# A change to a kernel

A Trainium2 kernel in Tile for eight cores. Each change is traced through the code before it is run; then its result is given, and at the end why.

## The inputs

From the reference program:

~~~python
D_MODEL = 1024
BATCH = 1
SEQ = 256
DEPTH = 1
N_Q_HEADS = 8
N_KV_HEADS = 4
GQA_GROUP = N_Q_HEADS // N_KV_HEADS
HEAD_DIM = 128
WINDOW = 128
BLOCK = 128
N_HALO = -(-WINDOW // BLOCK)
NEG_INF = -1e30
CONV_CH = D_MODEL
CONV_WIDTH = 31
CONV_PAD = (CONV_WIDTH - 1) // 2
CONV_IN_W = 2 * CONV_CH
Q_W = N_Q_HEADS * HEAD_DIM
KV_W = N_KV_HEADS * HEAD_DIM
GATE_W = 2 * D_MODEL
Q_OFF = CONV_IN_W
K_OFF = Q_OFF + Q_W
V_OFF = K_OFF + KV_W
G_OFF = V_OFF + KV_W
IN_WIDTH = G_OFF + GATE_W
N_GROUPS = 4
EXPERTS_PER_GROUP = 8
N_EXPERTS = N_GROUPS * EXPERTS_PER_GROUP
TOP_K = 2
EXPERT_HIDDEN = D_MODEL // 4
LN_EPS = 1e-5
DEEPNORM_ALPHA = (2.0 * DEPTH) ** 0.25
DEEPNORM_BETA = (8.0 * DEPTH) ** -0.25
kernel_name = "hybrid_conv_swa_hmoe_encoder"
_drawn_inputs = setup_float32
def setup_float32(seed: int = 0) -> dict:
    key = jax.random.key(0)
    ks = jax.random.split(key, 24)
    L, D = DEPTH, D_MODEL
    f32 = jnp.float32
    def nrm(k, shape, scale):
        return jax.random.normal(k, shape, f32) * scale
    x = nrm(ks[0], (BATCH, SEQ, D), 1.0)
    w_in = nrm(ks[1], (L, D, IN_WIDTH), D ** -0.5)
    w_in = w_in.at[:, :, V_OFF:V_OFF + KV_W].multiply(DEEPNORM_BETA)
    return {
        "x": x,
        "w_in": w_in,
        "b_gate": nrm(ks[2], (L, GATE_W), 0.02),
        "w_dw": nrm(ks[3], (L, CONV_WIDTH, CONV_CH), CONV_WIDTH ** -0.5),
        "b_dw": nrm(ks[4], (L, CONV_CH), 0.02),
        "conv_ln_g": 1.0 + nrm(ks[5], (L, CONV_CH), 0.02),
        "conv_ln_b": nrm(ks[6], (L, CONV_CH), 0.02),
        "w_conv_proj": nrm(ks[7], (L, CONV_CH, D), CONV_CH ** -0.5),
        "attn_sink": nrm(ks[8], (L, N_Q_HEADS), 0.5),
        "w_attn_proj": nrm(ks[9], (L, Q_W, D), Q_W ** -0.5),
        "w_out": nrm(ks[10], (L, D, D), D ** -0.5 * DEEPNORM_BETA),
        "ln1_g": 1.0 + nrm(ks[11], (L, D), 0.02),
        "ln1_b": nrm(ks[12], (L, D), 0.02),
        "w_router_group": nrm(ks[13], (L, D, N_GROUPS), D ** -0.5),
        "b_router_group": nrm(ks[14], (L, N_GROUPS), 0.01),
        "w_router_expert": nrm(ks[15], (L, D, N_EXPERTS), D ** -0.5),
        "b_router_expert": nrm(ks[16], (L, N_EXPERTS), 0.01),
        "w_gate_up": nrm(ks[17], (L, N_EXPERTS, D, 2 * EXPERT_HIDDEN), D ** -0.5),
        "w_down": nrm(ks[18], (L, N_EXPERTS, EXPERT_HIDDEN, D), EXPERT_HIDDEN ** -0.5 * DEEPNORM_BETA),
        "ln2_g": 1.0 + nrm(ks[19], (L, D), 0.02),
        "ln2_b": nrm(ks[20], (L, D), 0.02),
    }
def setup_float32(seed=0):
    import zlib
    import numpy as np
    out = dict(_drawn_inputs(seed))
    spreads = {}
    factors = {'b_gate': 8.0,
     'b_dw': 7.782,
     'conv_ln_g': 8.0,
     'conv_ln_b': 8.0,
     'attn_sink': 42.046,
     'b_router_group': 5.963,
     'b_router_expert': 17.347,
     'ln2_g': 8.122,
     'ln2_b': 8.38}
    for name, (base, spread) in spreads.items():
        noise = np.random.default_rng([zlib.crc32(name.encode()), seed]).standard_normal(out[name].shape)
        drawn = base * np.exp(spread * noise) if base else spread * noise
        out[name] = __import__('jax').numpy.asarray(drawn.astype(out[name].dtype))
    for name, factor in factors.items():
        out[name] = (out[name] * factor).astype(out[name].dtype)
    return out
def setup_inputs():
    return {k: jnp.asarray(v).astype(jnp.bfloat16) for k, v in setup_float32(0).items()}
~~~

## The kernel

This version passes the check below. Parts that the changes do not touch are left out, as marked.

~~~python
import numpy as np
import concourse.bass as bass
from concourse import mybir
BF = mybir.dt.bfloat16
HF = mybir.dt.float16
F32 = mybir.dt.float32
I32 = mybir.dt.int32
ACT = mybir.ActivationFunctionType
ALU = mybir.AluOpType
AX = mybir.AxisListType
ET = mybir.EngineType
ALL8 = ("core_a", "core_b", "hbm")
ALPHA = 2.0 ** 0.25
EPS = 1e-5
GROUPS = [list(range(8))]
CAP = 64
def input_shard_spec():
    return {
        "w_dw": (None, None, ALL8),
        "b_dw": (None, ALL8),
        "w_conv_proj": (None, None, ALL8),
        "w_attn_proj": (None, None, ALL8),
        "w_out": (None, ALL8, None),
        "attn_sink": (None, ALL8),
        "w_router_group": (None, ALL8, None),
        "w_router_expert": (None, ALL8, None),
    }
def kernel(tc, ins, outs):
    nc = tc.nc
    pid = nc.sync.partition_id()
    slopes = np.repeat((2.0 ** -np.arange(1, 9, dtype=np.float32))[:, None], 128, axis=1)
    slope_tab = nc.inline_tensor(np.ascontiguousarray(slopes.astype(np.float32)))
    w_in = ins["w_in"][0].rearrange("(k p) n -> p k n", p=128)
    def after(inst, dep):
        tc.add_manual_dep(
            inst.ins, dep.ins.name,
            mybir.DependencyInfo(mybir.DependencyClass.Sync, mybir.DependencyReason.DATA),
            reason="keep the DMA queues free for the exchange",
        )
    with (
        tc.tile_pool(name="sb", bufs=1) as sb,
        tc.tile_pool(name="wk", bufs=3) as wk,
        tc.tile_pool(name="ov", bufs=1) as ov,
        tc.tile_pool(name="ps", bufs=4, space=bass.MemoryType.PSUM) as ps,
        tc.tile_pool(name="psb", bufs=1, space=bass.MemoryType.PSUM) as psb,
    ):
        def S(shape, dt, name):
            return sb.tile(shape, dt, name=name)
        def G(shape, dt, name):
            return ps.tile(shape, dt, name=name, tag="g")
        def B4(i, shape, dt, name):
            return psb.tile(shape, dt, name=name, tag=f"b{i}")
# ... lines 53 to 57 left out
        x1t = [S([128, 8, 128], HF, f"x1t{b}") for b in range(2)]
        wr = S([128, 8, 36], BF, "wr")
        mk = S([128, 2, 4], BF, "mk")
        cw = S([128, 2, 4], F32, "cw")
        m_rx = [S([128, 2, 4, 128], HF, f"m_rx{i}") for i in range(2)]
        f_all = [S([128, 4, 128], BF, f"f_all{i}") for i in range(4)]
        shared = [h_rx, st_rx, s_all, o_all, *y_rx, *x1t, wr, mk, cw, *m_rx, *f_all]
        with (
            tc.collective(replica_groups=GROUPS, shared_outs=[t[:] for t in shared], sems=16) as cc,
            tc.manual_schedule(engines={ET.PE, ET.DVE, ET.Activation, ET.Pool, ET.SP}),
        ):
            (sem_h, sem_st, sem_s, sem_o, sem_y0, sem_y1, sem_x, sem_k, sem_c, sem_m0, sem_m1, sem_w, *sem_f) = cc.sems
            def bcast(dst, src, sem, **kw):
                n = cc.remote_dma_broadcast_einops(dst, src, remote_sem=sem, **kw)
                return n, cc.last_trigger
            x_sb = S([128, 2, 1024], BF, "x_sb")
            nc.sync.dma_start(out=x_sb[:, 0, :], in_=ins["x"][0, 0:128, :])
            nc.scalar.dma_start(out=x_sb[:, 1, :], in_=ins["x"][0, 128:256, :])
            V = S([16, 256], BF, "V")
            nc.vector.memset(V[:], 0.0)
            onesf = S([128, 512], BF, "onesf")
            nc.vector.memset(onesf[:], 1.0)
            nc.scalar.dma_start(
                out=V[:].rearrange("p (a c) -> p a c", c=64)[:, 0:4:3, :],
                in_=ins["w_dw"][0, 0:31:2, :].rearrange("p (a c) -> p a c", c=64))
            nc.scalar.dma_start(out=V[0:15, 64:192], in_=ins["w_dw"][0, 1:31:2, :])
            def wslice(off, name, parts=1, dep=None):
                t = S([128, 8, 128], BF, name)
                w = 8 // parts
                for i in range(parts):
                    d = nc.sync.dma_start(out=t[:, i * w:(i + 1) * w, :], in_=w_in[:, i * w:(i + 1) * w, bass.ds(off, 128)])
                    if dep is not None and i == 0:
                        after(d, dep)
                return t
            w_g = wslice(pid * 128 + 1024, "w_g", 2)
            w_a = wslice(pid * 128, "w_a", 2)
            bdr = S([1, 128], BF, "bdr")
            nc.sync.dma_start(out=bdr[:], in_=ins["b_dw"][:, :])
            kvo = (pid // 2) * 128
            w_q = wslice(pid * 128 + 2048, "w_q")
            slope = S([128, 1], F32, "slope")
            nc.sync.dma_start(out=slope[:], in_=slope_tab[bass.ds(pid, 1), :].rearrange("a p -> p a"))
            sink_b = S([128, 1], BF, "sink_b")
            nc.sync.dma_start(out=sink_b[:], in_=ins["attn_sink"][0].partition_broadcast(128))
            w_k = wslice(kvo + 3072, "w_k")
            gbc = S([8, 6, 128], BF, "gbc")
            gb = S([128, 6, 128], BF, "gb")
            def load_affine(i0, i1):
                for i in range(i0, i1):
                    nme = ["conv_ln_g", "conv_ln_b", "ln1_g", "ln1_b", "ln2_g", "ln2_b"][i]
                    nc.sync.dma_start(out=gbc[:, i, :], in_=ins[nme][0].rearrange("(j c) -> j c", c=128))
            load_affine(0, 2)
            w_v = wslice(kvo + 3584, "w_v")
            load_affine(2, 6)
            wrs = S([128, 36], BF, "wrs")
            nc.sync.dma_start(out=wrs[:, 0:4], in_=ins["w_router_group"][0])
            nc.sync.dma_start(out=wrs[:, 4:36], in_=ins["w_router_expert"][0])
            vecs = S([2, 128], BF, "vecs")
            nc.sync.dma_start(out=vecs[:], in_=ins["b_gate"][0].rearrange("(k c p) -> k c p", k=2, p=128)[:, bass.ds(pid, 1), :])
            dist = S([128, 2, 256], F32, "dist")
            nc.gpsimd.iota(dist[:], pattern=[[-128, 2], [1, 256]], base=0, channel_multiplier=-1, allow_small_or_imprecise_dtypes=True)
            ident = S([128, 128], BF, "ident")
            nc.gpsimd.affine_select(out=ident[:], in_=onesf[:, 0:128], pattern=[[1, 128]], compare_op=ALU.is_equal, fill=0.0, base=0, channel_multiplier=-1)
            qi = S([128, 128], I32, "qi")
            nc.gpsimd.iota(qi[:], pattern=[[1, 128]], base=128, channel_multiplier=-1)
            tri = S([128, 128], BF, "tri")
            nc.gpsimd.affine_select(out=tri[:], in_=onesf[:, 0:128], pattern=[[1, 128]], compare_op=ALU.is_gt, fill=0.0, base=0, channel_multiplier=-1)
            slot = S([128, 256 - CAP], F32, "slot")
            nc.gpsimd.iota(slot[:], pattern=[[1, 256 - CAP]], base=0, channel_multiplier=0, allow_small_or_imprecise_dtypes=True)
            sj0 = S([8, 128], BF, "sj0")
            nc.gpsimd.affine_select(out=sj0[:], in_=onesf[0:8, 0:128], pattern=[[1, 128]], compare_op=ALU.is_ge, fill=0.0, base=0, channel_multiplier=-16)
            sj = S([8, 128], BF, "sj")
            nc.gpsimd.affine_select(out=sj[:], in_=sj0[:], pattern=[[-1, 128]], compare_op=ALU.is_ge, fill=0.0, base=15, channel_multiplier=16)
            mhalf = S([128, 2], F32, "mhalf")
            nc.gpsimd.memset(mhalf[:], -0.5)
# ... lines 133 to 135 left out
            HP = S([128, 2, 288], HF, "HP")
            nc.vector.memset(HP[:], 0.0)
            nc.vector.scalar_tensor_tensor(out=dist[:], in0=dist[:], scalar=-1.0, in1=dist[:], op0=ALU.mult, op1=ALU.max)
            far = S([128, 2, 256], F32, "far")
# ... lines 140 to 143 left out
            for i in range(3):
                nc.tensor.matmul(warm[:], lhsT=onesf[:, 0:128], rhs=onesf[:], start=True, stop=True)
            PAD = 0
            for i in range(PAD):
                nc.tensor.matmul(warm[:, 0:4], lhsT=onesf[:, 0:128], rhs=onesf[:, 0:4], start=True, stop=True)
            xT = S([128, 8, 256], BF, "xT")
            tps = []
            for b in range(2):
# ... lines 152 to 154 left out
                for i in range(2):
# ... lines 156 to 158 left out
                    else:
                        nc.scalar.copy(o, tp[i][:])
            vps = G([128, 2, 16], BF, "vps")
            for h in range(2):
# ... lines 163 to 165 left out
            DG = [S([128, 16, 64], BF, f"DG{h}") for h in range(2)]
            def diag(eng, h, a, b):
                eng.tensor_tensor(
                    out=DG[h][:, a:b, :], in0=id2[:].unsqueeze(1).to_broadcast([128, b - a, 64]),
                    in1=vT[:, h, a:b].unsqueeze(2).to_broadcast([128, b - a, 64]), op=ALU.mult)
            diag(nc.vector, 0, 0, 16)
            diag(nc.gpsimd, 1, 8, 16)
            diag(nc.vector, 1, 0, 8)
            def proj(w, name):
                p = G([128, 256], F32, name)
                for k in range(8):
                    nc.tensor.matmul(p[:], lhsT=w[:, k, :], rhs=xT[:, k, :], start=(k == 0), stop=(k == 7))
                return p
            gp = proj(w_g, "gp")
            th = S([128, 256], F32, "th")
            nc.scalar.activation(th[:], gp[:], ACT.Tanh, scale=0.5)
            ap_ = proj(w_a, "ap")
            bdp = B4(2, [128, 128], F32, "bdp")
            nc.tensor.matmul(bdp[:], lhsT=onesf[0:1, 0:128], rhs=bdr[:], start=True, stop=True)
            for h in range(2):
                r = slice(64 * h, 64 * h + 64)
                nc.vector.scalar_tensor_tensor(out=HP[r, h, 15:271], in0=th[r, :], scalar=1.0, in1=ap_[r, :], op0=ALU.add, op1=ALU.mult)
                q = slice(64 - 64 * h, 128 - 64 * h)
                nc.vector.tensor_copy(HP[q, h, 14:270], HP[r, h, 15:271])
            cp = [B4(b, [128, 2, 64], F32, f"cp{b}") for b in range(2)]
            for h in range(2):
                for b in range(2):
                    for p in range(16):
                        nc.tensor.matmul(cp[b][:, h, :], lhsT=HP[:, h, bass.DynSlice(2 * p + b, 128, step=2)], rhs=DG[h][:, p, :],
                                         start=(h == 0 and p == 0), stop=(p == 15), skip_group_check=True)
            bdw = S([128, 128], BF, "bdw")
            nc.scalar.copy(bdw[:], bdp[:])
            nslope = S([128, 1], F32, "nslope")
            nc.vector.tensor_scalar(out=nslope[:], in0=slope[:], scalar1=-(128.0 ** 0.5), scalar2=None, op0=ALU.mult)
            bias = S([128, 2, 256], F32, "bias")
            nc.vector.scalar_tensor_tensor(out=bias[:], in0=dist[:], scalar=nslope[:, 0:1], in1=far[:], op0=ALU.mult, op1=ALU.add)
            sink = S([128, 1], F32, "sink")
            nc.vector.tensor_copy(sink[:], sink_b[:])
            identh = S([128, 128], HF, "identh")
            nc.gpsimd.tensor_copy(identh[:], ident[:])
            q1 = S([128, 128], I32, "q1")
            nc.vector.tensor_scalar(out=q1[:], in0=qi[:], scalar1=15, scalar2=None, op0=ALU.bitwise_and)
            Qm = S([128, 128], F32, "Qm")
            nc.vector.tensor_scalar(out=Qm[:], in0=q1[:], scalar1=0, scalar2=1.0 / 1024, op0=ALU.is_equal, op1=ALU.mult)
            h_tx = S([128, 2, 128], HF, "h_tx")
            st_tx = S([128, 4], F32, "st_tx")
            jk = S([128, 128], F32, "jk")
            for b in range(2):
                h_near = nc.vector.scalar_tensor_tensor(
                    out=h_tx[:, b, :], in0=cp[b][:].rearrange("p h c -> p (h c)"), scalar=1.0, in1=bdw[:],
                    op0=ALU.mult, op1=ALU.add, accum_out=st_tx[:, b:b + 1])
                nc.scalar.activation(jk[:], h_tx[:, b, :], ACT.Square, accum_out=st_tx[:, 2 + b:3 + b])
            n, h_sent = bcast(h_rx[:].rearrange("p b c -> p (b c)"), h_tx[:].rearrange("p b c -> p (b c)"), sem_h, rearrange="R (S q) f -> S (R q) f")
            cc.wait_inc(sem_h, n, acquire=[h_rx[:]])
            n, _ = bcast(st_rx[:], st_tx[:], sem_st, rearrange="R (S q) f -> S (R q) f")
            cc.wait_inc(sem_st, n, acquire=[st_rx[:]])
            n, _ = bcast(wr[:], wrs[:], sem_w, repeat="R p n -> S p R n")
            cc.wait_inc(sem_w, n, acquire=[wr[:]])
            def whole(n, name, pat, dep=None):
                t = S([128, 8, 128], BF, name)
                d = nc.sync.dma_start(out=t[:], in_=ins[n][0].rearrange(pat, k=8))
                if dep is not None:
                    after(d, dep)
                return t
            w_ga = wslice(pid * 128 + 5120, "w_ga", dep=h_near)
            w_gc = wslice(pid * 128 + 4096, "w_gc")
            wcp = whole("w_conv_proj", "wcp", "(k p) n -> p k n")
            wo = S([128, 1024], BF, "wo")
            nc.sync.dma_start(out=wo[:], in_=ins["w_out"][0])
            qp = proj(w_q, "qp")
            qT = S([128, 256], HF, "qT")
            nc.scalar.copy(qT[:], qp[:])
            def affine(i):
                gbp = B4(2 + i, [128, 3, 128], F32, f"gbp{i}")
                nc.tensor.matmul(gbp[:].rearrange("p i c -> p (i c)"), lhsT=sj[:], rhs=gbc[:, 3 * i:3 * i + 3, :].rearrange("p i c -> p (i c)"), start=True, stop=True)
                nc.scalar.copy(gb[:, 3 * i:3 * i + 3, :], gbp[:])
            affine(0)
            def ln_stats(stats, nm_, pool_pow=False):
                sp_ = G([128, 4], F32, nm_ + "sp")
                nc.tensor.matmul(sp_[:], lhsT=Qm[:], rhs=stats, start=True, stop=True)
                sv = S([128, 4], F32, nm_ + "sv")
                nc.vector.tensor_add(sv[:], sp_[:], eps4[:])
                mu = sv[:, 0:2]
                va = S([128, 2], F32, nm_ + "va")
                nc.vector.scalar_tensor_tensor(out=va[:], in0=mu, scalar=-1.0, in1=mu, op0=ALU.mult, op1=ALU.mult)
                rs = S([128, 2], F32, nm_ + "rs")
                if pool_pow:
                    vb = S([128, 2], F32, nm_ + "vb")
                    nc.vector.tensor_add(vb[:], va[:], sv[:, 2:4])
                    nc.gpsimd.tensor_tensor(out=rs[:], in0=vb[:], in1=mhalf[:], op=ALU.pow)
                else:
                    for b in range(2):
                        nc.scalar.activation(rs[:, b:b + 1], sv[:, 2 + b:3 + b], ACT.Sqrt, bias=va[:, b:b + 1])
                return mu, rs
            def ln_center(z, mu, gi, nm_, sd=None):
                zc = S([128, 2, 128], F32, nm_ + "zc")
                for b in range(2):
                    nc.vector.scalar_tensor_tensor(out=zc[:, b, :], in0=z[b], scalar=mu[:, b:b + 1], in1=gb[:, gi, :], op0=ALU.subtract, op1=ALU.mult)
                if sd is not None:
                    nc.vector.reciprocal(sd[:], sd[:])
                return zc
            def ln_out(zc, rs, gi, out_ap, b):
                return nc.vector.scalar_tensor_tensor(out=out_ap, in0=zc[:, b, :], scalar=rs[:, b:b + 1], in1=gb[:, gi + 1, :], op0=ALU.mult, op1=ALU.add)
            kp = G([128, 256], F32, "kp")
            for k in range(3):
                nc.tensor.matmul(kp[:], lhsT=w_k[:, k, :], rhs=xT[:, k, :], start=(k == 0), stop=False)
            mu, rs = ln_stats(st_rx[:], "cl", True)
            for k in range(3, 8):
                nc.tensor.matmul(kp[:], lhsT=w_k[:, k, :], rhs=xT[:, k, :], start=False, stop=(k == 7))
            kT = S([128, 256], HF, "kT")
            nc.scalar.copy(kT[:], kp[:])
            zc = ln_center([h_rx[:, b, :] for b in range(2)], mu, 0, "cl")
            sp = G([128, 2, 256], F32, "sp")
            for b in range(2):
                nc.tensor.matmul(sp[:, b, :], lhsT=qT[:, b * 128:(b + 1) * 128], rhs=kT[:], start=True, stop=True)
            vp = G([128, 2, 128], F32, "vp")
            for b in range(2):
# ... lines 283 to 291 left out
            dg = S([128, 2, 128], HF, "dg")
            def scores(b):
                nc.vector.tensor_tensor_reduce(out=sc[:, b, :], in0=sp[:, b, :], in1=bias[:, b, :], scale=128.0 ** -0.5, scalar=sink[:, 0:1], op0=ALU.add, op1=ALU.max, accum_out=mx[:, b:b + 1])
                nc.vector.tensor_scalar(out=nm[:, b:b + 1], in0=mx[:, b:b + 1], scalar1=-1.0, scalar2=None, op0=ALU.mult)
            ga = proj(w_ga, "ga")
            rd = [S([128, 1], F32, f"rd{b}") for b in range(2)]
            def probs(b):
                nc.scalar.activation(pe[:, b, :], sc[:, b, :], ACT.Exp, bias=nm[:, b:b + 1], accum_out=den[:, b:b + 1])
                nc.scalar.activation(es[:, b:b + 1], nm[:, b:b + 1], ACT.Exp, bias=sink[:, 0:1])
            def normalizer(b):
                nc.vector.tensor_add(rd[b][:], den[:, b:b + 1], es[:, b:b + 1])
                nc.vector.reciprocal(rd[b][:], rd[b][:])
                nc.vector.tensor_scalar(out=dg[:, b, :], in0=identh[:], scalar1=rd[b][:, 0:1], scalar2=None, op0=ALU.mult)
# ... lines 305 to 310 left out
                ln_out(zc, rs, 0, hn[:, b, :], b)
                nc.scalar.activation(ht[:, b, :], hn[:, b, :], ACT.Tanh, scale=0.5)
            scores(1)
            stp = G([128, 2, 128], HF, "stp")
            s_tx = S([128, 8, 16, 2], HF, "s_tx")
            for b in range(2):
                nc.vector.scalar_tensor_tensor(out=s2[:, b, :], in0=ht[:, b, :], scalar=1.0, in1=hn[:, b, :], op0=ALU.add, op1=ALU.mult)
                nc.tensor.transpose(stp[:, b, :], s2[:, b, :], identh[:])
            probs(1)
            normalizer(0)
            s_near = nc.vector.tensor_scalar(
                out=s_tx[:].rearrange("c j q b -> c b j q"), in0=stp[:].rearrange("c b (j q) -> c b j q", q=16),
                scalar1=0.5, scalar2=None, op0=ALU.mult)
            n, s_sent = bcast(s_all[:], s_tx[:].rearrange("c j q b -> c j (q b)"), sem_s, repeat="R p k t -> S p R k t")
            cc.wait_inc(sem_s, n, acquire=[s_all[:]])
            wap = whole("w_attn_proj", "wap", "(p k) n -> p k n", s_near)
            normalizer(1)
            nc.scalar.copy(v_sb[:], vp[:])
            tpp = [G([128, 256], F32, f"tpp{j}") for j in range(2)]
            gc = proj(w_gc, "gc")
            for b in range(2):
                for j in range(2):
                    nc.tensor.matmul(tpp[j][:, b * 128:(b + 1) * 128], lhsT=pe[:, b, j * 128:(j + 1) * 128], rhs=dg[:, b, :], start=(b == 0), stop=True, skip_group_check=True)
            pT = S([128, 2, 256], HF, "pT")
            nc.vector.tensor_copy(pT[:, 0, :], tpp[0][:])
            nc.scalar.copy(pT[:, 1, :], tpp[1][:])
            op_ = B4(3, [128, 256], F32, "op")
            for j in range(2):
                o_near = nc.tensor.matmul(op_[:], lhsT=v_sb[:, j, :], rhs=pT[:, j, :], start=(j == 0), stop=(j == 1))
            o_tx = S([128, 256], HF, "o_tx")
            nc.vector.tensor_copy(o_tx[:], op_[:])
            n, o_sent = bcast(o_all[:], o_tx[:], sem_o, repeat="R (a k) t -> S (R a) k t", sizes={"k": 8})
            cc.wait_inc(sem_o, n, acquire=[o_all[:]])
            xo = S([128, 2, 128], BF, "xo")
            xov = ins["x"][0].rearrange("(r q b) (j c) -> r j q b c", q=16, b=2, c=128)
            for b in range(2):
                d = nc.sync.dma_start(out=xo[:, b, :], in_=xov[bass.ds(pid, 1), :, :, b, :][0])
                if b == 0:
                    after(d, o_near)
            br = S([1, 36], BF, "br")
            nc.sync.dma_start(out=br[:, 0:4], in_=ins["b_router_group"][:, :])
            nc.sync.dma_start(out=br[:, 4:36], in_=ins["b_router_expert"][:, :])
            E = S([128, 8 * 144], BF, "E")
            nc.gpsimd.memset(E[:], 0.0)
            nc.gpsimd.tensor_scalar(
                out=E[:].rearrange("p (j r) -> p j r", r=144)[:, :, 0:16],
                in0=q1[:].rearrange("p (j r) -> p j r", r=16), scalar1=0, scalar2=None, op0=ALU.is_equal)
            xoa = S([128, 2, 128], HF, "xoa")
            nc.gpsimd.tensor_scalar(out=xoa[:], in0=xo[:], scalar1=ALPHA, scalar2=None, op0=ALU.mult)
            wgu_all = S([128, 4, 8, 512], BF, "wgu")
            wdn_all = S([128, 4, 2, 1024], BF, "wdn")
            wgu = [wgu_all[:, e] for e in range(4)]
            wdn = [wdn_all[:, e] for e in range(4)]
            pieces = []
            for e in range(4):
                src = ins["w_gate_up"][0].rearrange("e (k p) n -> e p k n", p=128)
                for i in range(4):
                    pieces.append((wgu[e][:, 2 * i:2 * i + 2, :], src, e, slice(2 * i, 2 * i + 2)))
                src = ins["w_down"][0].rearrange("e (k p) n -> e p k n", p=128)
                for i in range(2):
                    c = slice(512 * i, 512 * i + 512)
                    pieces.append((wdn[e][:, :, c], src[:, :, :, c], e, slice(0, 2)))
            def load_experts(k, dep=None):
                for i in range(k):
                    if not pieces:
                        return
                    dst, src, e, sl = pieces.pop(0)
                    d = nc.sync.dma_start(out=dst, in_=src[bass.ds(pid + 8 * e, 1)][0, :, sl, :])
                    if i == 0 and dep is not None:
                        after(d, dep)
            load_experts(4)
            def keep_warm(k, n=128):
                w = G([128, 512], F32, "kw")
                for i in range(k * 512 // n):
                    nc.tensor.matmul(w[:, 0:n], lhsT=onesf[:, 0:128], rhs=onesf[:, 0:n], start=True, stop=True)
            cop = G([128, 8, 32], F32, "cop")
            for k in range(8):
                nc.tensor.matmul(cop[:], lhsT=wcp[:, k, :], rhs=s_all[:, :, k, :], start=(k == 0), stop=(k == 7))
            tg = [S([128, 256], F32, f"tg{i}") for i in range(2)]
            gbT = G([128, 2], BF, "gbT")
            nc.tensor.transpose(gbT[:], vecs[:], ident[0:2, 0:2])
            gbias = S([128, 2], F32, "gbias")
            nc.scalar.activation(gbias[:], gbT[:], ACT.Copy, scale=0.5)
            nc.scalar.activation(tg[1][:], ga[:], ACT.Tanh, scale=0.5, bias=gbias[:, 1:2])
            nc.scalar.activation(tg[0][:], gc[:], ACT.Tanh, scale=0.5, bias=gbias[:, 0:1])
            affine(1)
            nc.scalar.activation(jk[:, 0:2], gbias[:], ACT.Sqrt, scale=0.0)
            mix = [S([128, 256], HF, f"mix{i}") for i in range(3)]
            nc.vector.scalar_tensor_tensor(out=mix[0][:], in0=tg[0][:], scalar=1.0, in1=cop[:].rearrange("p a b -> p (a b)"), op0=ALU.add, op1=ALU.mult)
            keep_warm(3)
            aop = G([128, 256], F32, "aop")
            for k in range(8):
                nc.tensor.matmul(aop[:], lhsT=wap[:, k, :], rhs=o_all[:, k, :], start=(k == 0), stop=(k == 7))
            nc.vector.scalar_tensor_tensor(out=mix[1][:], in0=tg[1][:], scalar=1.0, in1=aop[:], op0=ALU.add, op1=ALU.mult)
            nc.vector.tensor_add(mix[2][:], mix[0][:], mix[1][:])
            keep_warm(3)
            yp = [B4(i, [128, 512], F32, f"yp{i}") for i in range(4)]
            mv = mix[2][:].rearrange("c (p b) -> c b p", b=2)
            for hf in range(2):
                for b in range(2):
                    nc.tensor.matmul(yp[2 * hf + b][:], lhsT=mv[:, b, :], rhs=wo[:, hf * 512:hf * 512 + 512], start=True, stop=True)
            def exchange(bk, tx, rx, sems, scale):
                for hf in range(2):
                    s0 = scale if isinstance(scale, float) else scale[:, 0:1]
                    s1 = scale if isinstance(scale, float) else scale[:, 1:2]
                    nc.vector.tensor_scalar(out=tx[hf][:, 0, :], in0=bk[2 * hf][:], scalar1=s0, scalar2=None, op0=ALU.mult)
                    near = nc.scalar.activation(tx[hf][:, 1, :], bk[2 * hf + 1][:], ACT.Copy, scale=s1)
                    n, t = bcast(rx[hf][:].rearrange("p b j c -> p (b j c)"), tx[hf][:].rearrange("p b c -> p (b c)"), sems[hf], rearrange="R (S q) f -> S (R q) f")
                    cc.wait_inc(sems[hf], n, acquire=[rx[hf][:]])
                return near
            y_tx = [S([128, 2, 512], HF, f"y_tx{i}") for i in range(2)]
            y_sent = exchange(yp, y_tx, y_rx, [sem_y0, sem_y1], 0.5)
            load_experts(5, y_sent)
            def fold(rx, res, nm_):
                fo = [G([128, 128], F32, nm_ + str(b)) for b in range(2)]
                for b in range(2):
                    nc.tensor.matmul(fo[b][:], lhsT=identh[:], rhs=res[:, b, :], start=True, stop=False)
                for h in range(2):
                    for b in range(2):
                        for j in range(4):
                            nc.tensor.matmul(fo[b][:], lhsT=E[:, (4 * h + j) * 128:(4 * h + j + 1) * 128], rhs=rx[h][:, b, j, :], start=False, stop=(h == 1 and j == 3))
                fp = [t[:] for t in fo]
                st = S([128, 4], F32, nm_ + "st")
# ... lines 434 to 438 left out
                fp = [zz[:, 0, :], fp[1]]
                return fp, st
            keep_warm(5, 64)
            fp, st = fold(y_rx, xoa, "f1")
# ... lines 443 to 448 left out
            for b in range(2):
                d = ln_out(zc, sd, 2, x1h[:, b, :], b)
                if b == 0:
                    x_near = d
                k, x_sent = bcast(x1t[b][:], x1h[:, b, :], sem_x, repeat="R (j q) c -> S (R q) j c", sizes={"q": 16})
                n += k
            cc.wait_inc(sem_x, n, acquire=[x1t[0][:], x1t[1][:]])
            load_experts(1, x_near)
            x1T = S([128, 8, 2, 16], HF, "x1T")
            for b in range(2):
# ... lines 459 to 461 left out
            lp = G([32, 36], F32, "lp")
            nc.tensor.matmul(lp[:], lhsT=onesf[0:1, 0:32], rhs=br[:], start=True, stop=False)
            for j in range(8):
                nc.tensor.matmul(lp[:], lhsT=x1T[:, j].rearrange("c b q -> c (b q)"), rhs=wr[:, j, :], start=False, stop=(j == 7))
            gmax = S([32, 1], F32, "gmax")
            nc.vector.tensor_reduce(out=gmax[:], in_=lp[:, 0:4], axis=AX.X, op=ALU.max)
# ... lines 468 to 475 left out
            nc.vector.tensor_scalar(out=k_tx[:].rearrange("p e g -> p g e"), in0=em[:], scalar1=top[:, 1:2], scalar2=None, op0=ALU.is_ge)
            n, k_sent = bcast(mk[:], k_tx[:].rearrange("p e g -> p (e g)"), sem_k, rearrange="R (b q) (S g) -> S (R q) b g", sizes={"b": 2, "q": 16})
            cc.wait_inc(sem_k, n, acquire=[mk[:]])
            load_experts(99, k_near)
            keep_warm(5)
            nmx = S([32, 2], F32, "nmx")
# ... lines 482 to 491 left out
            pp = G([128, 2, 4], F32, "pp")
            nc.tensor.matmul(pp[:], lhsT=tri[:], rhs=mk[:], start=True, stop=False, skip_group_check=True)
            nc.tensor.matmul(pp[:, 1, :], lhsT=onesf[:, 0:128], rhs=mk[:, 0, :], start=False, stop=True, skip_group_check=True)
            cnt = G([128, 4], F32, "cnt")
            for b in range(2):
# ... lines 497 to 503 left out
            P = [Pall[:, :, 2 * t:2 * t + 2, :] for t in range(2)]
# ... lines 505 to 511 left out
            nc.vector.tensor_scalar(out=c_tx[:].rearrange("p e g -> p g e"), in0=exm[:].rearrange("p (g e) -> p g e", e=8), scalar1=rr[:, 0:1], scalar2=None, op0=ALU.mult)
            n, c_sent = bcast(cw[:], c_tx[:].rearrange("p e g -> p (e g)"), sem_c, rearrange="R (b q) (S g) -> S (R q) b g", sizes={"b": 2, "q": 16})
            cc.wait_inc(sem_c, n, acquire=[cw[:]])
            xa1 = S([128, 2, 128], HF, "xa1")
            nc.scalar.activation(xa1[:], x1h[:], ACT.Copy, scale=ALPHA)
            ci = S([128, 1], I32, "ci")
            thr = S([128, 3], F32, "thr")
            nc.gpsimd.iota(thr[:], pattern=[[CAP, 3]], base=CAP, channel_multiplier=0, allow_small_or_imprecise_dtypes=True)
            wtok = S([128, 2], F32, "wtok")
            xg = S([128, 8, 4 * CAP], HF, "xg")
            for i in range(4):
# ... lines 523 to 528 left out
                else:
                    nc.scalar.copy(xg[:, 2 * i:2 * i + 2, :], gps[:])
            over = S([128, 4, 3], F32, "over")
            nc.vector.tensor_tensor(out=over[:], in0=cnt[:].unsqueeze(2).to_broadcast([128, 4, 3]), in1=thr[:].unsqueeze(1).to_broadcast([128, 4, 3]), op=ALU.is_gt)
# ... lines 533 to 547 left out
            def block_slots(n, pool):
                sel = pool.tile([128, 3, 12], F32, name="sel", tag="sel")
                nc.vector.tensor_scalar(out=sel[:, 0, :], in0=slot[:, 1:13], scalar1=tops[:, 0, bass.ds(n, 1)], scalar2=None, op0=ALU.is_equal)
                nc.vector.tensor_tensor(out=sel[:, 1:3, :], in0=posx[:].rearrange("p b e i -> p b (e i)"), in1=sel[:, 0:1, :].to_broadcast([128, 2, 12]), op=ALU.mult)
                pw = pool.tile([128, 2], F32, name="pw", tag="pw")
                nc.vector.tensor_reduce(out=pw[:], in_=sel[:, 1:3, :], axis=AX.X, op=ALU.add)
                Pw = pool.tile([128, 2, CAP], BF, name="Pw", tag="Pw")
                nc.vector.tensor_tensor(out=Pw[:], in0=pw[:].unsqueeze(2).to_broadcast([128, 2, CAP]), in1=slot[:, 0:CAP].unsqueeze(1).to_broadcast([128, 2, CAP]), op=ALU.is_equal)
                return Pw
            Pw0 = block_slots(0, wk)
            def swiglu(g, u, shape, tag, wk=wk):
                t = wk.tile(shape, F32, name="mt", tag="mt" + tag)
                nc.scalar.activation(t[:], g, ACT.Silu)
                act = wk.tile(shape, HF, name="act", tag="act" + tag)
                nc.vector.tensor_mul(act[:], t[:], u)
                return act
            def gate_up(e, order=[(k, j) for j in range(4) for k in range(8)]):
                gu = G([128, 4, CAP], F32, f"gu{e}")
                for n, (k, j) in enumerate(order):
                    nc.tensor.matmul(gu[:, j, :], lhsT=wgu[e][:, k, j * 128:(j + 1) * 128], rhs=xg[:, k, e * CAP:e * CAP + CAP],
                                     start=(k == 0 and (j == 0 or order[0][0] == order[1][0] - 1)), stop=(k == 7), skip_group_check=True)
                    if n % 8 == 7:
                        yield
                a = swiglu(gu[:, 0:2, :], gu[:, 2:4, :], [128, 2, CAP], "")
                yield [a[:, i, :] for i in range(2)]
            mp = [B4(i, [128, 512], F32, f"mp{i}") for i in range(4)]
            PT = [S([128, 2, 128], BF, f"PT{t}") for t in range(2)]
            def down_pair(t, acts, order, w=256):
                ys = [S([128, 512], HF, f"ys{t}{hf}") for hf in range(2)]
                ysl = [G([128, w], F32, f"ysl{t}{q}") for q in range(1024 // w)]
                for i, hb, qs in order:
                    for q in qs:
                        nc.tensor.matmul(ysl[q][CAP * i:CAP * i + CAP, :], lhsT=acts[i][hb], rhs=wdn[2 * t + i][:, hb, q * w:q * w + w],
                                         start=(hb == 0), stop=(hb == 1), skip_group_check=True)
                for q, y in enumerate(ysl):
                    (nc.vector.tensor_copy, nc.scalar.copy)[q % 2](ys[q * w // 512][:, q * w % 512:q * w % 512 + w], y[:])
                return ys
            def scatter(pt, ys, start, stop):
                for hf in range(2):
                    for b in range(2):
                        nc.tensor.matmul(mp[2 * hf + b][:], lhsT=pt[:, b, :], rhs=ys[hf][:], start=start, stop=stop, skip_group_check=True)
# ... lines 589 to 600 left out
            def left_over(n, Pw, between=None):
                step = (lambda: next(between)) if between is not None else (lambda: None)
                xw = ov.tile([128, 8, CAP], HF, name="xw", tag="xw")
# ... lines 604 to 618 left out
                PTw = ov.tile([CAP, 2, 128], BF, name="PTw", tag="PTw")
# ... lines 620 to 624 left out
                aw = ov.tile([128, 2, CAP], HF, name="aw", tag="aw")
                nc.vector.tensor_copy(aw[:], awp[:])
                yw = [ov.tile([CAP, 512], HF, name=f"yw{hf}", tag=f"yw{hf}") for hf in range(2)]
# ... lines 628 to 632 left out
                scatter(PTw, yw, False, True)
            def last_pair(stop):
                ys1 = down_pair(1, acts[2:4], [(0, 0, [0, 1]), (0, 1, [0, 1])] + [(i, hb, [q + 2 * (1 - i)]) for hb in range(2) for q in range(2) for i in (1, 0)] + [(1, 0, [2, 3]), (1, 1, [2, 3])])
                yield
                scatter(PT[1], ys1, False, stop)
                yield
# ... lines 639 to 655 left out
            for b in range(2):
                ln_out(zc, sd, 4, x2[:, b, :], b)
                for i in range(2):
                    fv = f_all[2 * b + i]
                    n, _ = bcast(fv[:], x2[64 * i:64 * i + 64, b, :], sem_f[2 * b + i], repeat="R (j q) c -> S (R q) j c", sizes={"q": 16})
                    cc.wait_inc(sem_f[2 * b + i], n, acquire=[fv[:]])
        for b in range(2):
            for i in range(2):
# ... lines 664 to 666 left out
~~~

## The check

Each version is built for the chip and then run in the instruction-level simulator with its race detector on. The run must end, and the outputs must be finite and agree with the reference within bounds. A version can fail by a data race, a semaphore race, a deadlock, NaN or inf, wrong values, a read of memory that it has not written, or a refusal by the build. The simulator fills memory that was never written with NaN and refuses most reads of bytes that still belong to an earlier tile. Tile gives a tile its slot at its first write; tiles of one tag take their slots in the order in which the code first writes them, while other ready work may be reordered; a deadlock over slots is found when the kernel is built. The race detector takes semaphore waits and drains, with what follows from them, as order. Queue order serves between TensorE's matmuls and transposes, except in the row-tile case below; on another engine it does not order a compute instruction's write after an earlier compute instruction's read, whatever the distance. It also counts as data races, when nothing orders them, two engines on one PSUM bank and 32-partition quadrant, reads included; two matmuls from different row tiles of one tiling mode into one bank and quadrant; and two Pool instructions in which different Q7 cores both read or both write the same 16 partitions, the cores being counted from each operand's start partition. A wait on an engine's compute instruction covers its earlier compute instructions. Most reads of SBUF or PSUM bytes last written under another tensor's name are refused, padding included.

## Change 1, to the kernel above

~~~diff
--- before.py
+++ after.py
@@ -108,10 +108,9 @@
                     nc.sync.dma_start(out=gbc[:, i, :], in_=ins[nme][0].rearrange("(j c) -> j c", c=128))
             load_affine(0, 2)
             w_v = wslice(kvo + 3584, "w_v")
-            load_affine(2, 6)
-            wrs = S([128, 36], BF, "wrs")
-            nc.sync.dma_start(out=wrs[:, 0:4], in_=ins["w_router_group"][0])
-            nc.sync.dma_start(out=wrs[:, 4:36], in_=ins["w_router_expert"][0])
+            w_ga = S([128, 8, 128], BF, "w_ga")
+            gav = w_in[:, :, bass.ds(pid * 128 + 5120, 128)]
+            nc.sync.dma_start(out=w_ga[:, 0:4, :], in_=gav[:, 0:4, :])
             vecs = S([2, 128], BF, "vecs")
             nc.sync.dma_start(out=vecs[:], in_=ins["b_gate"][0].rearrange("(k c p) -> k c p", k=2, p=128)[:, bass.ds(pid, 1), :])
             dist = S([128, 2, 256], F32, "dist")
@@ -191,7 +190,7 @@
             for h in range(2):
                 for b in range(2):
                     for p in range(16):
-                        nc.tensor.matmul(cp[b][:, h, :], lhsT=HP[:, h, bass.DynSlice(2 * p + b, 128, step=2)], rhs=DG[h][:, p, :],
+                        cp_near = nc.tensor.matmul(cp[b][:, h, :], lhsT=HP[:, h, bass.DynSlice(2 * p + b, 128, step=2)], rhs=DG[h][:, p, :],
                                          start=(h == 0 and p == 0), stop=(p == 15), skip_group_check=True)
             bdw = S([128, 128], BF, "bdw")
             nc.scalar.copy(bdw[:], bdp[:])
@@ -219,27 +218,51 @@
             cc.wait_inc(sem_h, n, acquire=[h_rx[:]])
             n, _ = bcast(st_rx[:], st_tx[:], sem_st, rearrange="R (S q) f -> S (R q) f")
             cc.wait_inc(sem_st, n, acquire=[st_rx[:]])
-            n, _ = bcast(wr[:], wrs[:], sem_w, repeat="R p n -> S p R n")
-            cc.wait_inc(sem_w, n, acquire=[wr[:]])
             def whole(n, name, pat, dep=None):
                 t = S([128, 8, 128], BF, name)
                 d = nc.sync.dma_start(out=t[:], in_=ins[n][0].rearrange(pat, k=8))
                 if dep is not None:
                     after(d, dep)
                 return t
-            w_ga = wslice(pid * 128 + 5120, "w_ga", dep=h_near)
+            after(nc.sync.dma_start(out=w_ga[:, 4:8, :], in_=gav[:, 4:8, :]), cp_near)
             w_gc = wslice(pid * 128 + 4096, "w_gc")
             wcp = whole("w_conv_proj", "wcp", "(k p) n -> p k n")
             wo = S([128, 1024], BF, "wo")
             nc.sync.dma_start(out=wo[:], in_=ins["w_out"][0])
+            wap = whole("w_attn_proj", "wap", "(p k) n -> p k n")
+            xo = S([128, 2, 128], BF, "xo")
+            xov = ins["x"][0].rearrange("(r q b) (j c) -> r j q b c", q=16, b=2, c=128)
+            for b in range(2):
+                nc.sync.dma_start(out=xo[:, b, :], in_=xov[bass.ds(pid, 1), :, :, b, :][0])
+            wgu_all = S([128, 4, 8, 512], BF, "wgu")
+            wdn_all = S([128, 4, 2, 1024], BF, "wdn")
+            wgu = [wgu_all[:, e] for e in range(4)]
+            wdn = [wdn_all[:, e] for e in range(4)]
+            pieces = []
+            for e in range(4):
+                src = ins["w_gate_up"][0].rearrange("e (k p) n -> e p k n", p=128)
+                for i in range(4):
+                    pieces.append((wgu[e][:, 2 * i:2 * i + 2, :], src, e, slice(2 * i, 2 * i + 2)))
+                src = ins["w_down"][0].rearrange("e (k p) n -> e p k n", p=128)
+                for i in range(2):
+                    c = slice(512 * i, 512 * i + 512)
+                    pieces.append((wdn[e][:, :, c], src[:, :, :, c], e, slice(0, 2)))
+            def load_experts(k, dep=None):
+                for i in range(k):
+                    if not pieces:
+                        return
+                    dst, src, e, sl = pieces.pop(0)
+                    d = nc.sync.dma_start(out=dst, in_=src[bass.ds(pid + 8 * e, 1)][0, :, sl, :])
+                    if i == 0 and dep is not None:
+                        after(d, dep)
             qp = proj(w_q, "qp")
             qT = S([128, 256], HF, "qT")
             nc.scalar.copy(qT[:], qp[:])
-            def affine(i):
-                gbp = B4(2 + i, [128, 3, 128], F32, f"gbp{i}")
-                nc.tensor.matmul(gbp[:].rearrange("p i c -> p (i c)"), lhsT=sj[:], rhs=gbc[:, 3 * i:3 * i + 3, :].rearrange("p i c -> p (i c)"), start=True, stop=True)
-                nc.scalar.copy(gb[:, 3 * i:3 * i + 3, :], gbp[:])
-            affine(0)
+            def affine(t, i0, i1):
+                gbp = B4(t, [128, i1 - i0, 128], F32, f"gbp{t}")
+                nc.tensor.matmul(gbp[:].rearrange("p i c -> p (i c)"), lhsT=sj[:], rhs=gbc[:, i0:i1, :].rearrange("p i c -> p (i c)"), start=True, stop=True)
+                nc.scalar.copy(gb[:, i0:i1, :], gbp[:])
+            affine(2, 0, 2)
             def ln_stats(stats, nm_, pool_pow=False):
                 sp_ = G([128, 4], F32, nm_ + "sp")
                 nc.tensor.matmul(sp_[:], lhsT=Qm[:], rhs=stats, start=True, stop=True)
@@ -323,7 +346,14 @@
                 scalar1=0.5, scalar2=None, op0=ALU.mult)
             n, s_sent = bcast(s_all[:], s_tx[:].rearrange("c j q b -> c j (q b)"), sem_s, repeat="R p k t -> S p R k t")
             cc.wait_inc(sem_s, n, acquire=[s_all[:]])
-            wap = whole("w_attn_proj", "wap", "(p k) n -> p k n", s_near)
+            load_experts(1, s_near)
+            load_affine(2, 6)
+            wrs = S([128, 36], BF, "wrs")
+            nc.sync.dma_start(out=wrs[:, 0:4], in_=ins["w_router_group"][0])
+            nc.sync.dma_start(out=wrs[:, 4:36], in_=ins["w_router_expert"][0])
+            br = S([1, 36], BF, "br")
+            nc.sync.dma_start(out=br[:, 0:4], in_=ins["b_router_group"][:, :])
+            nc.sync.dma_start(out=br[:, 4:36], in_=ins["b_router_expert"][:, :])
             normalizer(1)
             nc.scalar.copy(v_sb[:], vp[:])
             tpp = [G([128, 256], F32, f"tpp{j}") for j in range(2)]
@@ -341,15 +371,8 @@
             nc.vector.tensor_copy(o_tx[:], op_[:])
             n, o_sent = bcast(o_all[:], o_tx[:], sem_o, repeat="R (a k) t -> S (R a) k t", sizes={"k": 8})
             cc.wait_inc(sem_o, n, acquire=[o_all[:]])
-            xo = S([128, 2, 128], BF, "xo")
-            xov = ins["x"][0].rearrange("(r q b) (j c) -> r j q b c", q=16, b=2, c=128)
-            for b in range(2):
-                d = nc.sync.dma_start(out=xo[:, b, :], in_=xov[bass.ds(pid, 1), :, :, b, :][0])
-                if b == 0:
-                    after(d, o_near)
-            br = S([1, 36], BF, "br")
-            nc.sync.dma_start(out=br[:, 0:4], in_=ins["b_router_group"][:, :])
-            nc.sync.dma_start(out=br[:, 4:36], in_=ins["b_router_expert"][:, :])
+            n, _ = bcast(wr[:], wrs[:], sem_w, repeat="R p n -> S p R n")
+            cc.wait_inc(sem_w, n, acquire=[wr[:]])
             E = S([128, 8 * 144], BF, "E")
             nc.gpsimd.memset(E[:], 0.0)
             nc.gpsimd.tensor_scalar(
@@ -357,28 +380,7 @@
                 in0=q1[:].rearrange("p (j r) -> p j r", r=16), scalar1=0, scalar2=None, op0=ALU.is_equal)
             xoa = S([128, 2, 128], HF, "xoa")
             nc.gpsimd.tensor_scalar(out=xoa[:], in0=xo[:], scalar1=ALPHA, scalar2=None, op0=ALU.mult)
-            wgu_all = S([128, 4, 8, 512], BF, "wgu")
-            wdn_all = S([128, 4, 2, 1024], BF, "wdn")
-            wgu = [wgu_all[:, e] for e in range(4)]
-            wdn = [wdn_all[:, e] for e in range(4)]
-            pieces = []
-            for e in range(4):
-                src = ins["w_gate_up"][0].rearrange("e (k p) n -> e p k n", p=128)
-                for i in range(4):
-                    pieces.append((wgu[e][:, 2 * i:2 * i + 2, :], src, e, slice(2 * i, 2 * i + 2)))
-                src = ins["w_down"][0].rearrange("e (k p) n -> e p k n", p=128)
-                for i in range(2):
-                    c = slice(512 * i, 512 * i + 512)
-                    pieces.append((wdn[e][:, :, c], src[:, :, :, c], e, slice(0, 2)))
-            def load_experts(k, dep=None):
-                for i in range(k):
-                    if not pieces:
-                        return
-                    dst, src, e, sl = pieces.pop(0)
-                    d = nc.sync.dma_start(out=dst, in_=src[bass.ds(pid + 8 * e, 1)][0, :, sl, :])
-                    if i == 0 and dep is not None:
-                        after(d, dep)
-            load_experts(4)
+            load_experts(4, o_near)
             def keep_warm(k, n=128):
                 w = G([128, 512], F32, "kw")
                 for i in range(k * 512 // n):
@@ -393,7 +395,7 @@
             nc.scalar.activation(gbias[:], gbT[:], ACT.Copy, scale=0.5)
             nc.scalar.activation(tg[1][:], ga[:], ACT.Tanh, scale=0.5, bias=gbias[:, 1:2])
             nc.scalar.activation(tg[0][:], gc[:], ACT.Tanh, scale=0.5, bias=gbias[:, 0:1])
-            affine(1)
+            affine(3, 2, 6)
             nc.scalar.activation(jk[:, 0:2], gbias[:], ACT.Sqrt, scale=0.0)
             mix = [S([128, 256], HF, f"mix{i}") for i in range(3)]
             nc.vector.scalar_tensor_tensor(out=mix[0][:], in0=tg[0][:], scalar=1.0, in1=cop[:].rearrange("p a b -> p (a b)"), op0=ALU.add, op1=ALU.mult)
~~~

### Trace

Step 1. The hunks, in order.
- Loads: `load_affine(2, 6)` and the `wrs` loads leave; tile `w_ga` and its first half (k 0 to 3) enter before `vecs`.
- Conv loop: the matmul's handle is kept as `cp_near`.
- After the `st_rx` exchange: the `wr` broadcast leaves; the second half of `w_ga` (k 4 to 7) waits on `cp_near`; `wap`, `xo`, the expert tiles, `pieces` and `load_experts` come up; `affine` takes a tag and an index range, called with (2, 0, 2).
- After the `s_all` exchange: `load_experts(1, s_near)`, `load_affine(2, 6)`, `wrs` and `br` loads replace `wap`.
- After the `o_all` exchange: the `xo` and `br` loads leave; the `wr` broadcast on `sem_w` enters.
- After `xoa`: the definitions leave; `load_experts(4)` gains `o_near`.
- Before the mixing: `affine(1)` becomes `affine(3, 2, 6)`.

Step 2. `w_ga`. Do two DMAs fill all of it? `w_ga[:, 0:4, :]` and `w_ga[:, 4:8, :]` take k 0..3 and 4..7 from `gav`, at columns `pid * 128 + 5120`, the offset the removed `wslice` used. `gav` is an AP with a register offset sliced again; `src[bass.ds(pid + 8 * e, 1)][0, :, sl, :]` has that form too. `proj(w_ga, "ga")` reads k=0, a middle k=4 and k=7, each written under the same tile name, and Tile orders the reads after both DMAs.

Step 3. `cp_near`. Which matmul does the name hold after the loop? First trip is h=0, b=0, p=0; the last is h=1, b=1, p=15, and that one remains. Can SP's wait on it close a cycle? Those matmuls need `HP` and `DG`, thus `w_g`, `w_a`, `x_sb` and `V`. All are issued on SP or Activation before the wait. The matmuls do not read `w_ga`, and PE reaches `ga` later. No edge runs back.

Step 4. `affine(2, 0, 2)`. It allocates [128,2,128] fp32, 1024 bytes, on tag b2, after `bdp`, which `bdw`'s copy has read earlier in the code. The operands are `sj` [8,128] and `gbc[:, 0:2]`, [8,256], filled by `load_affine(0, 2)`. The copy writes `gb` 0 and 1. The first norm uses `gb[:, gi, :]` with gi=0 and `gb[:, gi + 1, :]`, indices 0 and 1. Both are written before use.

Step 5. `affine(3, 2, 6)`. Does four rows fit one bank? 4 * 128 * 4 = 2048 bytes and 512 columns, exactly what the Trainium skill's PSUM page gives as one bank and one matmul's limit. The right operand is `gbc[:, 2:6]`, flattening to 512 contiguous elements. It writes `gb` 2..5; `ln_out(zc, sd, 2, ...)` and `ln_out(zc, sd, 4, ...)` read 3 and 5, their centring presumably 2 and 4. Formerly index 2 came with `affine(0)`; its only need is in the `f1` norm, which follows `fold`, after this call. The b3 order is `op`, `gbp3`, `yp3`, `mp3`: `op` was read by the `o_tx` copy, and `yp` waits on the `gb` copy. Thus one bank, no two engines at once under Tile's dependencies.

Step 6. Late `gbc` rows. While `affine(2, 0, 2)` reads rows 0..1, later DMAs write 2..5 of the same tile: disjoint bytes. Tile's tracked access puts the reads of `affine(3, 2, 6)` after those DMAs, so NaN from unwritten rows cannot reach `gb`.

Step 7. `s_near`. SP now waits there ahead of `gbc` 2..5, `wrs` and `br`. Does anything leading to `s_near` need them? `s_near` needs `stp`, so `s2`, `ht`, `hn`, so `zc`, `rs`, `gb` 0..1, `h_rx`, `st_rx`. PE passes `kp`, `sp`, `vp` and `ga` first: `w_k`, `w_v`, `w_q`, `w_ga` all precede on SP. `gc` follows the transposes and `w_gc` is also ahead. None sits behind the wait. Lines 283 to 291 and 305 to 310 are not visible; they keep their places, and no removed load is known to serve them.

Step 8. The moved `wr` broadcast. Who writes `wrs` first? Columns 0:4 and 4:36 arrive by two DMAs, after `s_near`, and the broadcast is later in the code. Can eight cores block each other? Each sender needs only its own `wrs` load and earlier exchanges; no core's `s_near` or `o_near` needs `wr`. So every increment of `sem_w` is eventually sent, whichever engine holds the wait. `sem_w` remains used by one exchange, one `wait_inc` with its own `n`. The reader `lp` comes after `acquire=[wr[:]]`, and `wr` has no other writer or earlier reader for an early peer to disturb.

Step 9. The name `n`. The last value left before the x exchange is now `wr`'s count, not `o`'s. `n += k` there would inherit it if nothing resets. In the kernel above, an inherited `o` count would make `sem_x` wait for more than arrives; that version runs to its end, so the reset must lie in lines 443 to 448. The same reset covers the new value.

Step 10. Removed waits. `wap` loses `s_near` and `xo` loses `o_near`. Did these protect bytes? Both tiles come from `sb`, one slot under a distinct name, with no earlier reader; the waits' stated reason is "keep the DMA queues free for the exchange". Data readers stay tracked: `aop` on `wap`, `xoa` on `xo`, the bias matmul on `br`. On the Pool engine, `E` and `xoa` stand in their old order.

Step 11. Expert pieces. There are 4 * (4 + 2) = 24. The calls now pop 1, 4, 5, 1, then the remaining 13 through `load_experts(99, k_near)`; before they popped 4, 5, 1 and 14. Every piece is popped once. `load_experts` is defined before its first call, and `o_near` exists before the second. The second's wait sits on SP after `s_near`; `o_near` needs `v_sb`, `pT` and `dg`, none loaded behind it. The tile total is unchanged.

Step 12. Weighing. No printed line shows a fault. The riskiest new access is `affine(3, 2, 6)` reading late `gbc` rows into a full bank; `load_affine(2, 6)` ahead of it and 512 columns close it. The remaining doubt is in the collective's handling of the later `wr` exchange. The forecast is that the version passes.

Verdict before the run: it passes the check (chance of passing: 88 in 100).

### Result

The version passed the check.

## Why change 1 passed

A near version read memory that it had not written, or went out of bounds:

~~~text
concourse.bass_interp.WorkerFailure: Worker process crashed during simulation: 1 (exit code 1), 2 (exit code 1), 3 (exit code 1), 4 (exit code 1), 5 (exit code 1), 6 (exit code 1), 7 (exit code 1), 8 (exit code 1)
Worker 1 raised RuntimeError: Attempt to read data for sbuf tensor gbc_159 (id: 33) accessed memory that's partially uninitialized
(The other workers' errors are in this exception's `raised`, and on stderr.)
~~~

From that version to this one:

~~~diff
--- before.py
+++ after.py
@@ -259,9 +259,9 @@
             qT = S([128, 256], HF, "qT")
             nc.scalar.copy(qT[:], qp[:])
-            def affine(i):
-                gbp = B4(2 + i, [128, 3, 128], F32, f"gbp{i}")
-                nc.tensor.matmul(gbp[:].rearrange("p i c -> p (i c)"), lhsT=sj[:], rhs=gbc[:, 3 * i:3 * i + 3, :].rearrange("p i c -> p (i c)"), start=True, stop=True)
-                nc.scalar.copy(gb[:, 3 * i:3 * i + 3, :], gbp[:])
-            affine(0)
+            def affine(t, i0, i1):
+                gbp = B4(t, [128, i1 - i0, 128], F32, f"gbp{t}")
+                nc.tensor.matmul(gbp[:].rearrange("p i c -> p (i c)"), lhsT=sj[:], rhs=gbc[:, i0:i1, :].rearrange("p i c -> p (i c)"), start=True, stop=True)
+                nc.scalar.copy(gb[:, i0:i1, :], gbp[:])
+            affine(2, 0, 2)
             def ln_stats(stats, nm_, pool_pow=False):
                 sp_ = G([128, 4], F32, nm_ + "sp")
@@ -396,5 +396,5 @@
             nc.scalar.activation(tg[1][:], ga[:], ACT.Tanh, scale=0.5, bias=gbias[:, 1:2])
             nc.scalar.activation(tg[0][:], gc[:], ACT.Tanh, scale=0.5, bias=gbias[:, 0:1])
-            affine(1)
+            affine(3, 2, 6)
             nc.scalar.activation(jk[:, 0:2], gbias[:], ACT.Sqrt, scale=0.0)
             mix = [S([128, 256], HF, f"mix{i}") for i in range(3)]
~~~

The place most easily broken is the first `affine` call. The change moves `load_affine(2, 6)` below the `s_all` exchange, so when the first call is written only `load_affine(0, 2)` has filled `gbc`, rows 0 and 1.

The near version still had `affine(0)` with `rhs=gbc[:, 3 * i:3 * i + 3, :]`, rows 0 to 2. Row 2, `ln1_g`, had no earlier write in the code, and Tile makes a read wait only for writes traced before it. The message names `gbc_159` as "partially uninitialized", which fits two written rows out of three; the message names no instruction, but the two versions differ only in `affine` and its calls, and `affine(1)` read rows 3 to 5 after their loads, so the reader is this matmul. The deciding rule, no read of unwritten memory, comes from the check and the message.

In the kernel before the change the same three-row call was safe because `load_affine(2, 6)` stood above it.

`affine(2, 0, 2)` narrows the read to the two loaded rows, and the first norm uses only `gb` 0 and 1. `affine(3, 2, 6)` then makes `gb` 2 to 5 after the late loads. Its output is 4 * 128 * 4 = 2048 bytes per partition and 512 columns, exactly the one-bank limit that the Trainium skill's PSUM page gives.

On a chip. No chip run of this version is shown, and a pass in the simulator leaves that open.

The trace in hindsight. The forecast was right. Steps 4 and 6 decided it: step 4 matched the first call's rows 0 and 1 to `load_affine(0, 2)`, and step 6 put the reads of rows 2 to 5 after their loads. Step 5 recounted the bank: 512 columns, 2048 bytes. Step 11's pieces also recount: 1 + 4 + 5 + 1 + 13 = 24.



Step 9 inferred a reset of `n` in lines left out, and step 7 left two omitted ranges open. Step 5 took the use of `gb` 2 as presumed. The pass settles for the simulator step 12's doubt about the later `wr` exchange; in it `cc.wait_inc` holds no engine, and this core's later accesses of `wr` wait.

To carry over. When a load of some rows of a tile moves below an existing reader, compare the reader's slice with the rows still loaded above it, and check that the remaining rows are processed after the moved load and before their first use.
